# A change to a kernel

A Trainium2 kernel in raw Bass. Each change is traced through the code before it is run; then its result is given, and at the end why.

## The inputs

From the reference program:

~~~python
D_MODEL = 1024
BATCH = 1
SEQ = 256
DEPTH = 2
HEAD_DIM = 64
N_Q_HEADS = 8
N_KV_HEADS = 2
GQA_GROUP = N_Q_HEADS // N_KV_HEADS
ATTN_WIDTH = N_Q_HEADS * HEAD_DIM
KV_WIDTH = N_KV_HEADS * HEAD_DIM
QKV_COLS = ATTN_WIDTH + 2 * KV_WIDTH
CONV_WIDTH = D_MODEL - ATTN_WIDTH
IN_COLS = QKV_COLS + 3 * CONV_WIDTH
D_FF = 2752
BLOCK = 128
WINDOW = 128
N_BUCKETS = 32
MAX_DISTANCE = 128
GRID_W = 64
ROPE_THETA = 10000.0
SHORT_K = 3
HYENA_EMB = 33
HYENA_FILTER_WIDTH = 64
HYENA_MIN_DECAY = math.log(1e-2) / 0.3
HYENA_MAX_DECAY = math.log(1e-2) / 1.5
EPS = 1e-6
NEG_INF = -1e30
N_EVEN = (DEPTH + 1) // 2
N_ODD = DEPTH // 2
DA_HEADS = 4
DA_HEAD_DIM = 64
DA_WIDTH = DA_HEADS * 2 * DA_HEAD_DIM
CONV_CH = 512
CONV_WIDTH_2 = 31
SB_HEADS = 8
SB_HEAD_DIM = 64
SB_WIDTH = SB_HEADS * SB_HEAD_DIM
N_BRANCH = 3
Q_BLOCK = 128
MAX_POS_OFFSET = 1024
NEG_INF_2 = -1e30
IN_SIZES = (DA_WIDTH, DA_WIDTH, DA_WIDTH, 2 * CONV_CH, SB_WIDTH, SB_WIDTH, SB_WIDTH, N_BRANCH * D_MODEL)
def setup_inputs(seed=0):
    out = dict(first_inputs(seed))
    for name, value in second_inputs(seed + 1).items():
        if name != "x":
            out[name + "_2"] = value
    return out
def setup_inputs(seed=0):
    import zlib
    import numpy as np
    out = dict(_drawn_inputs(seed))
    spreads = {}
    factors = {'a_qk_g': 8.0,
     'a_sink': 8.0,
     'b_conv_b': 5.237,
     'c_qk_g': 8.0,
     'd_conv_b': 2.849,
     'd_f_b1': 3.05,
     'd_f_b2': 3.098,
     'd_f_b3': 3.26,
     'd_f_freq': 4.104,
     'norm_mix_g_2': 6.403,
     'qn_g_2': 8.0,
     'kn_g_2': 8.0,
     'lam_q1_2': 5.177,
     'lam_k1_2': 7.996,
     'lam_q2_2': 4.604,
     'lam_k2_2': 8.0,
     'subln_g_2': 6.625,
     'b_dw_2': 5.596,
     'conv_ln_g_2': 8.0,
     'conv_ln_b_2': 8.0,
     'b_proj_b_2': 6.734}
    for name, (base, spread) in spreads.items():
        noise = np.random.default_rng([zlib.crc32(name.encode()), seed]).standard_normal(out[name].shape)
        drawn = base * np.exp(spread * noise) if base else spread * noise
        out[name] = __import__('jax').numpy.asarray(drawn.astype(out[name].dtype))
    for name, factor in factors.items():
        out[name] = (out[name] * factor).astype(out[name].dtype)
    return out
~~~

## The kernel

This version passes the check below. Parts that the changes do not touch are left out, as marked.

~~~python
from contextlib import ExitStack
import math
import numpy as np
import concourse.bass as bass
from concourse import mybir
F32 = mybir.dt.float32
F32R = mybir.dt.float32r
I32 = mybir.dt.int32
ACT = mybir.ActivationFunctionType
ALU = mybir.AluOpType
AX = mybir.AxisListType.X
P = 128
D = 1024
KD = D // P
# ... lines 15 to 19 left out
NQ = 8
# ... lines 21 to 26 left out
TAPS = 31
EPS = 1e-6
NEG = -1e30
SECTIONS = 10
# ... lines 31 to 34 left out
RING = 6
SLAB = 2048
MODS = 3 * D
MODT = MODS // P
TOP = 8
WIDE_FROM, NARROW_FROM = 15, 31
# ... lines 41 to 45 left out
def routed_order():
# ... lines 47 to 50 left out
    first = 6
# ... lines 52 to 57 left out
ORDER = routed_order()
# ... lines 59 to 126 left out
    before = (k[:, None] < q[None, :]).astype(float).reshape(TB, P, T).transpose(1, 0, 2)
# ... lines 128 to 158 left out
class Ring:
# ... lines 160 to 165 left out
    def take(self, release):
        s = self.at
        self.at = (s + 1) % RING if s < RING else s + 1
        self.uses[s] += 1
        got = (s, 16 * self.uses[s], self.release[s])
        self.release[s] = release
        return got
def build(nc, A, out):
    ctx = ExitStack()
    with ctx:
# ... lines 176 to 181 left out
        def sem(name):
            return ctx.enter_context(nc.semaphore(name))
        ring = sb("ring", [P, RING, SLAB])
# ... lines 185 to 199 left out
        cond = sb("cond", [P, 2 * KD])
        wmod = sb("wmod", [P, 2, D])
        macc = sb("macc", [P, MODS])
# ... lines 203 to 228 left out
        sink, nsink = columns(NQ), columns(NQ)
# ... lines 230 to 253 left out
        ring_lo = rounded("ring_lo", [P, RING, SLAB], "ring")
# ... lines 255 to 258 left out
        assert place["vp"] == place["kz"] + 4 * 8 * T and place["macc"] == place["wmod"] + 4 * 2 * D
# ... lines 260 to 265 left out
        og = rounded("og", [P, 2, D], "work", 56 * T)
        tok_gate = rounded("tok_gate", [P, TB, GATHERED, 4], "axial")
        got = nc.alloc_sbuf_tensor_at("got", [P, 2, D], F32, offset=place["wmod"])
        hg = rounded("hg", [P, 2, KD * P], "macc")
        pre = nc.alloc_sbuf_tensor_at("pre", [P, 2 * T], F32, offset=place["macc"] + 4 * 2 * D)
        hidden_few = [nc.alloc_sbuf_tensor_at("hidden_few", [P, T], F32, offset=place["macc"] + 4 * (2 * D + 2 * T)), work[:, 64, :]]
        product = nc.alloc_sbuf_tensor_at("product", [P, T], F32, offset=place["macc"] + 4 * (2 * D + 3 * T))
        picks = rounded("picks", [P, 4, 4, P], "wmod")
# ... lines 274 to 293 left out
        bkt = h[:, 0:3, :].rearrange("p a t -> p (a t)")[0:32, :]
# ... lines 295 to 299 left out
        window, distance = pT_flat[0:NQ, 0:512], pT_flat[0:NQ, 512:1024]
        window_dram = nc.dram_tensor("window_scratch", [NQ, 512], F32, kind="Internal")
        gates_dram = nc.dram_tensor("gates_scratch", [DEPTH, N_EXPERTS, T], F32, kind="Internal")
        places_dram = nc.dram_tensor("places_scratch", [DEPTH, N_EXPERTS, T], F32, kind="Internal")
        rows_dram = [nc.dram_tensor(f"rows_scratch{l}", [1 + T, D], F32, kind="Internal") for l in range(DEPTH)]
        full = [sem(f"slab_full{i}") for i in range(RING + 3)]
        up_done, silu_done, gated_done, hid_done, down_done = (
            sem(n) for n in ("up_done", "silu_done", "gated_done", "hid_done", "down_done"))
        hi_done, lo_done, hid_parts, h_split = (sem(n) for n in ("hi_done", "lo_done", "hid_parts", "h_split"))
        x_done = sem("x_done")
        sums_done = sem("sums_done")
# ... lines 311 to 317 stand in the diff
        dve_step, act_step = sem("dve_step"), sem("act_step")
        cond_in, spectrum_in, table_done = (sem(n) for n in ("cond_in", "spectrum_in", "table_done"))
        consts_in, vecs_in, x_in, filter_in, masks_in, router_in, gates_out, window_out, bias_in = (
            sem(n) for n in ("consts_in", "vecs_in", "x_in", "filter_in", "masks_in", "router_in", "gates_out",
                             "window_out", "bias_in"))
        gates_in = [sem(f"gates_in{v}") for v in range(2)]
        places_in = [sem(f"places_in{v}") for v in range(2)]
        got_in = [sem(f"got_in{v}") for v in range(2)]
        sort_in, zero_row_in, rows_in, places_out, kz_cleared = (
            sem(n) for n in ("sort_in", "zero_row_in", "rows_in", "places_out", "kz_cleared"))
        order_ready = sem("order_ready")
        turned_in, hg_hi_done, hg_done = sem("turned_in"), sem("hg_hi_done"), sem("hg_done")
        pre_done, product_done, few_turned = sem("pre_done"), sem("product_done"), sem("few_turned")
        out_half, og_hi_done, og_done, spread_done, scattered = (
            sem(n) for n in ("out_half", "og_hi_done", "og_done", "spread_done", "scattered"))
        turned, columns_done, cond_done, zeroed = (sem(n) for n in ("turned", "columns_done", "cond_done", "zeroed"))
        f_mm, f_arg, f_sin, f_dec, f_sq, f_std, f_norm, f_kf = (
            sem(n) for n in ("f_mm", "f_arg", "f_sin", "f_dec", "f_sq", "f_std", "f_norm", "f_kf"))
        lam_exp = sem("lam_exp")
# ... lines 337 to 343 stand in the diff
        proj0 = 0
        taken0 = 0
# ... lines 346 to 349 left out
        for s in range(SECTIONS):
            kind = ("ffn", "ab", "ffn", "ffn", "cd", "ffn", "mix2", "moe", "mix2", "moe")[s]
            sec = {"s": s, "kind": kind, "tile0": tile0, "proj0": proj0, "taken0": taken0, "gated0": gated0,
                   "half0": half0, "split0": KD * split0,
                   "early": s in (2, 3, 5, 7, 9), "behind_mixer": s in (2, 5, 7, 9)}
            if kind == "ffn":
                ringplan.align(0 if s >= 3 else 3)
# ... lines 357 to 359 left out
                for u in range(n + 1):
                    after_up, after_down = (up_done, tile0 + 2 * u + 2), (down_done, tile0 + 2 * u + 2)
                    sec["slabs"].append([ringplan.take(after_up), ringplan.take(after_up), ringplan.take(after_down)])
# ... lines 363 to 366 left out
            elif kind == "moe":
                n = len(ORDER)
                first = 0 if ringplan.at > 3 else 3
                groups = (first, 3 - first, RING)
# ... lines 371 to 374 left out
                for u, (what, _) in enumerate(ORDER):
                    ringplan.align(groups[u % 3])
                    after_up, after_down = (up_done, tile0 + 2 * u + 2), (down_done, tile0 + 2 * u + 2)
                    sec["slabs"].append([ringplan.take(after_up), ringplan.take(after_up), ringplan.take(after_down)])
# ... lines 379 to 387 left out
                ringplan.align(groups[(n - 2) % 3] if groups[(n - 2) % 3] < RING else groups[(n - 3) % 3])
# ... lines 389 to 391 left out
            else:
# ... lines 393 to 397 left out
                for _, banks in order:
                    proj0 += banks
                    sec["slabs"].append(ringplan.take((proj_done, proj0)))
                taken0 += sum(b for _, b in order) - 4
            plan.append(sec)
        def joined(s):
            return s + 1 < SECTIONS and plan[s]["kind"] == "ffn" and plan[s + 1]["kind"] == "ffn"
# ... lines 405 to 424 left out
        def up_slab(slot, n=UNIT, ring=ring):
            return ring[:, slot, 0:KD * n].rearrange("p (k f) -> p k f", k=KD)
        def down_slab(slot, rows=P, ring=ring):
            return ring[0:rows, slot, :].rearrange("p (k f) -> p k f", k=2)
        def up_half(slot, t, m=P, ring=ring):
            return up_slab(slot, 2 * m, ring)[:, :, t * m:(t + 1) * m]
        def down_half(slot, t, rows=P, ring=ring):
            return down_slab(slot, rows, ring)[:, t, :]
        def up_hi(j, t, m=P, far=False):
            return (hi_far if far else hi)[:, 2 * j + t, 0:KD * m].rearrange("p (k f) -> p k f", k=KD)
        def unit_up(slot, low=False):
            both = (far_up_lo if low else far_up)[:, :, :] if slot == RING else (ring_lo if low else ring)[:, slot:slot + 2, :]
            return both.rearrange("p j (k f) -> p j k f", k=KD)
        def unit_down(slot, low=False):
            both = (far_down_lo[:, :] if low else far_down) if slot == RING + 2 else (ring_lo if low else ring)[:, slot, :]
# ... lines 440 to 448 left out
        def down_count(sec, u6, t, last=False):
            early = 2 if last and not joined(sec["s"]) else 0
            return u6 + (sec["half0"] + (5 + 3 * t - early))
# ... lines 452 to 464 left out
        class Signals:
            def __init__(self, prefix, totals):
                self.totals = totals
                self.sems = {n: sem(prefix + n) for n in {n: 0 for stage in totals for n in stage}}
# ... lines 469 to 479 left out
        mixing, route = Signals("x_", [AB, CD, MIX2, MIX2]), Signals("r_", [ROUTE, ROUTE])
        XS = [{"ffn": None, "ab": mixing.of(0), "cd": mixing.of(1), "mix2": mixing.of(2 + (s - 6) // 2), "moe": route.of((s - 6) // 2)}[plan[s]["kind"]]
# ... lines 482 to 496 stand in the diff
        FILTER_LOADS, SPECTRUM_LOADS = 11, 4
        block = ctx.enter_context(nc.Block())
        @block.sync
        def _(sp):
            def load(slab, dst, src):
                slot, _, release = slab
                if release is not None:
                    sp.wait_ge(*release)
                sp.dma_start(dst, src).then_inc(full[slot], 16)
            def small_loads():
                for g, rows in enumerate(GROUPS):
                    at = 0
                    for name, n in rows:
                        base, _, layer = name.partition(".")
# ... lines 511 to 527 left out
                sp.dma_start(pos_i, A["positions_2"][0].partition_broadcast(P)).then_inc(masks_in, 16)
                for l in range(DEPTH):
                    sp.dma_start(br[:, l, :], A["b_router_2"][l].partition_broadcast(P)).then_inc(masks_in, 16)
# ... lines 531 to 541 stand in the diff
                s, kind, slabs = sec["s"], sec["kind"], sec["slabs"]
                if kind == "ffn":
                    l, i = s // 3, (s % 3) // 2
                    a, b, c = slabs[0]
                    load(a, up_slab(a[0], REST), w1_dram[l, i][:, :, FFN_UNITS * UNIT:D_FF])
                    load(b, up_slab(b[0], REST), w3_dram[l, i][:, :, FFN_UNITS * UNIT:D_FF])
                    load(c, down_slab(c[0], REST_T), A["ffn_w2"][l, i, FFN_UNITS * UNIT:D_FF, :].rearrange("(k p) f -> p k f", p=REST_T))
                    w2 = A["ffn_w2"][l, i, 0:FFN_UNITS * UNIT, :].rearrange("(u k p) f -> u p k f", p=P, k=2)
                    for u in (1, 2):
                        a, b, c = slabs[u]
                        load(a, up_slab(a[0]), w1_dram[l, i][:, :, (u - 1) * UNIT:u * UNIT])
                        load(b, up_slab(b[0]), w3_dram[l, i][:, :, (u - 1) * UNIT:u * UNIT])
                        load(c, down_slab(c[0]), w2[u - 1])
                    with sp.Fori(1, FFN_UNITS // 2) as i2:
                        for v in (0, 1):
# ... lines 557 to 560 left out
                            sp.dma_start(up_slab(a), w1_dram[l, i][:, :, bass.ds(u * UNIT, UNIT)]).then_inc(full[a], 16)
                            sp.dma_start(up_slab(b), w3_dram[l, i][:, :, bass.ds(u * UNIT, UNIT)]).then_inc(full[b], 16)
                            sp.wait_ge(down_done, before)
                            sp.dma_start(down_slab(c), w2[u]).then_inc(full[c], 16)
                elif kind == "moe":
                    l = (s - 6) // 2
                    for n, (what, rank) in enumerate(ORDER):
# ... lines 568 to 576 left out
                        load(a, up_a, w1)
                        load(b, up_b, w3)
                        load(c, unit_down(c[0]), w2)
                elif kind == "mix2":
                    l = (s - 6) // 2
                    for n, c in enumerate(MIX2_ORDER):
                        load(slabs[n], up_slab(slabs[n][0]), in2_dram[l][:, :, c * UNIT:(c + 1) * UNIT])
                    for b, src in enumerate((pa_dram, pb_dram, pc_dram)):
                        for half in range(2):
                            q = slabs[28 + 2 * b + half]
                            load(q, proj_slab(q[0]), src[l][:, :, half * 512:(half + 1) * 512])
                    for c in range(4):
                        load(slabs[34 + c], up_slab(slabs[34 + c][0]), out2_dram[l][:, :, c * UNIT:(c + 1) * UNIT])
                else:
                    l = s // 3
                    for c in range(9):
                        load(slabs[c], up_slab(slabs[c][0]), in1_dram[l][:, :, c * UNIT:(c + 1) * UNIT])
                    for c in range(4):
                        load(slabs[9 + c], up_slab(slabs[9 + c][0]), out1_dram[l][:, :, c * UNIT:(c + 1) * UNIT])
            for b in range(TB):
                sp.wait_ge(out_copied, 2 * (b + 1))
                sp.dma_start(out[0, b * P:(b + 1) * P, :], h[:, 4 * b:4 * b + 4, :].rearrange("p k t -> p (k t)")).then_inc(out_stored, 16)
# ... lines 599 to 617 stand in the diff
                for n, (what, rank) in enumerate(ORDER):
                    if what not in ("wide", "narrow"):
                        continue
# ... lines 621 to 629 left out
            pool.wait_ge(zeroed, 5)
            for l in range(DEPTH):
                pool.dma_start(rows_dram[l].ap()[0:1, :], kz[0:1, 0:4, :].rearrange("p a t -> p (a t)")).then_inc(zero_row_in, 16)
# ... lines 633 to 639 stand in the diff
                if q == MADE_IN[8][0]:
                    routed_layer(0)
                    clear_keys()
                    pool.wait_ge(h_ready, KD * 9)
                if q >= 2:
                    pool.wait_ge(mod_step, q - 1)
                pool.dma_start(wmod[:, q % 2, :], w[l][k][:, at:at + D]).then_inc(mod_full[q % 2], 16)
            routed_layer(1)
        @block.tensor
        def _(pe):
            def here(slab):
                pe.wait_ge(full[slab[0]], slab[1])
# ... lines 652 to 666 left out
            def setup():
                pe.wait_ge(filter_in, 16 * FILTER_LOADS)
                for n, (w, rows) in enumerate(((fw1, 33), (fw2, 64), (fw3, 64))):
# ... lines 670 to 673 left out
                    if n == 0:
                        pe.matmul(bank[0][0:NQ, :], bkt[:, 0:NQ], bkt[:, 8:520], start=True, stop=True).then_inc(table_done, 1)
# ... lines 676 to 701 left out
            def sum_columns(n, columns, to, at=0):
                for i, j in enumerate(columns):
                    ins = pe.matmul(bank[to][:, at + i:at + i + 1], mod_sums(n)[:, j * P:(j + 1) * P], M["ones"][:, 0:1], start=True, stop=True)
                return ins
# ... lines 706 to 718 stand in the diff
            def three(o, w_hi, w_lo, x_hi, x_lo, start, stop):
                pe.matmul(o, w_hi, x_hi, start=start, stop=False, skip_group_check=True)
# ... lines 721 to 748 left out
            def down(slot, t, split, taken, rows=P, first=False, last=False):
# ... lines 750 to 752 left out
                for m in range(KD):
                    c = slice(m * P, (m + 1) * P)
                    ins = three(bank[4 + m // 2][:, (m % 2) * T:(m % 2 + 1) * T], w_hi[:, c], w[:, c], hid[0:rows, t, :], hid_lo[0:rows, t, :],
                                first and m % 2 == 0, False)
# ... lines 757 to 759 left out
            def units(sec, X):
# ... lines 761 to 766 left out
                down(slot[2], 0, first_counts(sec)[2], t0 + 1, rows, first=True)
                up(odd, 0, lambda j: up_count(sec, 6, j, 0))
                down(slot[2], 1, down_count(sec, 0, 1), t0 + 2, rows)
                def two_units(i, last):
                    tile, u6 = i * 4 + (t0 + 2), i * 12
                    pe.wait_ge(hid_done, tile)
                    up(odd, 1, lambda j: up_count(sec, u6 + 6, j, 1))
                    down(odd[2], 0, down_count(sec, u6 + 6, 0), tile + 1)
                    up(even, 0, lambda j: up_count(sec, u6 + 12, j, 0))
                    down(odd[2], 1, down_count(sec, u6 + 6, 1), tile + 2)
                    up(even, 1, lambda j: up_count(sec, u6 + 12, j, 1))
                    down(even[2], 0, down_count(sec, u6 + 12, 0), tile + 3)
                    if not last:
                        up(odd, 0, lambda j: up_count(sec, u6 + 18, j, 0))
# ... lines 781 to 786 stand in the diff
                w = up_slab(slab[0])
                if j >= 4:
# ... lines 789 to 823 left out
            def mixer1(sec, X):
# ... lines 825 to 861 left out
                for i in range(NQ):
                    if i + 1 < NQ:
# ... lines 864 to 872 left out
                value(NQ - 1)
# ... lines 874 to 881 left out
            def long_conv(s, X, taken0):
# ... lines 883 to 889 left out
                pe.wait_ge(*X("pv_done", NQ))
# ... lines 891 to 901 left out
            def mixer2(sec, X):
# ... lines 903 to 1006 left out
                last_value(7)
                pe.wait_ge(*X("lnd", 1 + CT))
# ... lines 1009 to 1015 stand in the diff
                if s == 8:
                    sum_columns(9, range(MODT // 2, MODT), 3, MODT // 2).then_inc(mod_summed, 1)
# ... lines 1018 to 1216 left out
            for b in range(TB):
                for half in range(2):
                    pe.wait_ge(x_done, 8 * (SECTIONS + 1))
# ... lines 1220 to 1223 left out
        def _(act):
# ... lines 1225 to 1229 left out
            def setup_loads():
                for n, name in enumerate(("c", "c_2")):
                    act.dma_start(cond[:, n * KD:(n + 1) * KD], A[name][0].rearrange("(p k) -> p k", p=P)).then_inc(cond_in, 16)
                act.dma_start(feat, A["k_feat"]).then_inc(filter_in, 16)
                act.dma_start(fw1, A["d_f_w1"][0]).then_inc(filter_in, 16)
                for n, name in enumerate(("d_f_b1", "d_f_b2", "d_f_b3", "d_f_freq")):
# ... lines 1236 to 1247 stand in the diff
                act.dma_start(decay, A["k_decay"]).then_inc(spectrum_in, 16)
                act.dma_start(dft, A["k_dft"]).then_inc(spectrum_in, 16)
                act.dma_start(idft, A["k_idft"]).then_inc(spectrum_in, 16)
                act.dma_start(axial[:, :, :].rearrange("p a t -> p (a t)"), A["k_axial"]).then_inc(consts_in, 16)
            def load_bias():
                act.wait_ge(window_out, 17)
                act.wait_ge(*sums("gate", 1))
                act.dma_start(bias, bass.AP(window_dram, 0, [[1, P], [512, NQ], [1, 384]])).then_inc(bias_in, 16)
# ... lines 1256 to 1275 left out
            def norm(sec):
# ... lines 1277 to 1283 left out
                if split and not sec["early"]:
# ... lines 1285 to 1288 left out
                act.activation(std[:, :], bank[2][:, 0:T], ACT.Sqrt, bias=eps, scale=1.0 / D).then_inc(std_done, 1)
                for k in range(KD):
                    act.wait_ge(scaled_done, KD * s + k + 1)
                    shift = modc[:, s % 3, k:k + 1]
                    if sec["kind"] == "ffn":
                        act.activation(hh[:, k, :], h[:, k, :], ACT.Identity, bias=shift).then_inc(h_ready, 1)
                        continue
                    act.activation(h[:, k, :], h[:, k, :], ACT.Identity, bias=shift).then_inc(h_ready, 1)
                if sec["kind"] == "ffn" and sec["early"]:
                    first_halves(sec, 2)
            def split_up(slots, t, count=None, m=P):
                for j in range(len(slots[0:2])):
                    if count is not None:
                        act.wait_ge(full[slots[j]], count(j))
                    act.activation(up_hi(j, t, m), up_half(slots[j], t, m), ACT.Copy).then_inc(hi_done, 1)
            def split_down(slot, t, freed=None, count=None, rows=P):
                if freed is not None:
                    act.wait_ge(down_done, freed)
                if count is not None:
                    act.wait_ge(full[slot], count)
# ... lines 1309 to 1318 left out
            def end_mixer(sec):
# ... lines 1320 to 1325 left out
                act.wait_ge(full[slots[1]], counts[1])
# ... lines 1327 to 1336 left out
            def units(sec, X):
# ... lines 1338 to 1346 left out
                def two_units(i, last):
                    tile = i * 4 + (t0 + 2)
                    silu_tile(0, tile)
                    split_up(even, 0, lambda j: i * 16 + slabs[2][j][1])
                    split_down(odd[2], 1, tile)
                    silu_tile(1, tile + 1)
                    split_up(even, 1)
                    split_down(even[2], 0, tile + 1, i * 16 + slabs[2][2][1])
                    silu_tile(0, tile + 2)
                    if not last:
                        split_up(odd, 0, lambda j: i * 16 + (16 + slabs[1][j][1]))
                    elif joined(sec["s"]):
                        first_halves(plan[sec["s"] + 1], 0)
                    split_down(even[2], 1, tile + 2)
                    silu_tile(1, tile + 3)
                    if last and joined(sec["s"]):
                        first_halves(plan[sec["s"] + 1], 1)
                    if not last:
                        split_up(odd, 1)
                        split_down(odd[2], 0, tile + 3, i * 16 + (16 + slabs[1][2][1]))
                with act.Fori(0, n // 2 - 1) as i:
                    two_units(i, False)
                two_units(n // 2 - 1, True)
            def take(sec, j, func=ACT.Copy, scale=1.0):
                act.wait_ge(proj_done, sec["proj0"] + j + 1)
                act.activation(tiles(2 * j, 2).rearrange("p a t -> p (a t)"), bank[4 + j % 4][:, :], func, scale=scale).then_inc(proj_taken, 1)
            def square(dst, src, done):
                act.activation(dst, src, ACT.Square).then_inc(done, 1)
            def roots(X, ms, stdn, dst, n, scale):
                for j in range(0, n, 2):
                    m = min(2, n - j)
                    act.wait_ge(*X(ms, j // 2 + 1))
                    act.activation(dst[:, j:j + m, :].rearrange("p a t -> p (a t)"), bank[j // 2][:, 0:m * T], ACT.Sqrt, bias=eps, scale=scale).then_inc(X[stdn], 1)
# ... lines 1380 to 1432 left out
            def mixer2(sec, X):
# ... lines 1434 to 1446 left out
                act.activation(std[:, :], bank[3][:, 0:T], ACT.Sqrt, bias=eps, scale=1.0 / CW).then_inc(X["lnd"], 1)
# ... lines 1448 to 1468 left out
                for t in range(CT):
                    act.wait_ge(*X("lnx", t + 1))
                    act.activation(glu[:, t, :], glu[:, t, :], ACT.Silu, bias=col("conv_ln_b_2", l * CT + t), scale=col("conv_ln_g_2", l * CT + t)).then_inc(X["lnd"], 1)
# ... lines 1472 to 1521 left out
            def routed(sec, X):
# ... lines 1523 to 1530 left out
                def split_ups(n, t):
# ... lines 1532 to 1536 left out
                    for j in range(2):
                        if t == 0:
                            act.wait_ge(full[slot + j], slabs[n][j][1])
                        act.activation(up_hi(j, t, P, n % 2), unit_up(slot)[:, j, :, t * P:(t + 1) * P], ACT.Copy).then_inc(hi_done, 1)
                def split_down(n, t):
                    slot, count, _ = slabs[n][2]
                    if n:
                        act.wait_ge(down_done, t0 + 2 * dense[dense.index(n) - 1] + t + 1)
                    act.wait_ge(full[slot], count)
# ... lines 1546 to 1562 left out
                def out_hi(n):
# ... lines 1564 to 1566 left out
                    gate = slot_gate[0:m, ORDER[n][1] - WIDE_FROM:ORDER[n][1] - WIDE_FROM + 1]
                    for half in range(2):
# ... lines 1569 to 1572 left out
                        act.activation(og[0:m, 0, half * 512:(half + 1) * 512], bank[2 + half][0:m, :], ACT.Identity, scale=gate).then_inc(og_hi_done, 1)
# ... lines 1574 to 1630 left out
            for sec, X in zip(plan, XS):
# ... lines 1632 to 1637 left out
                if s == 6:
# ... lines 1639 to 1641 left out
                    act.activation(trig[:, 0, :], trig[:, 0, :], ACT.Sin, bias=half_pi, scale=-1.0).then_inc(trig_done, 1)
# ... lines 1643 to 1652 left out
        def _(dve):
# ... lines 1654 to 1658 left out
            def wrap(dst, y, k):
# ... lines 1660 to 1664 left out
                then(dve.tensor_scalar(k, y, 1.0 / two_pi, magic, ALU.mult, ALU.add))
                then(dve.tensor_scalar(k, k, magic, None, ALU.subtract))
                for c in (c1, c2, c3):
                    then(dve.scalar_tensor_tensor(out=dst, in0=k, scalar=-c, in1=y, op0=ALU.mult, op1=ALU.add))
                    y = dst
                return dve.tensor_scalar(dst, dst, 3.1415925, -3.1415925, ALU.min, ALU.max)
            def add_mod(k):
                slot, count, _ = mod_slabs[k]
                acc, w = macc[:, 0:2 * D], ring[:, slot, :]
                dve.wait_ge(full[slot], count)
                c = cond[:, k:k + 1]
                if k == 0:
                    dve.wait_ge(cond_done, 1)
                    dve.tensor_scalar(acc, w, c, None, ALU.mult).then_inc(first_mod, 1)
                else:
                    dve.wait_ge(first_mod, k)
                    dve.scalar_tensor_tensor(out=acc, in0=w, scalar=c, in1=acc, op0=ALU.mult, op1=ALU.add).then_inc(first_mod, 1)
            mod_next = [0]
            def add_mods(count, upto):
                for q in range(mod_next[0], min(mod_next[0] + count, upto)):
                    n, k, third = mod_at(q)
                    acc, w = mod_sums(n)[:, third * D:(third + 1) * D], wmod[:, q % 2, :]
                    c = cond[:, (0 if n < 6 else KD) + k:(0 if n < 6 else KD) + k + 1]
                    dve.wait_ge(mod_full[q % 2], 16 * (q // 2 + 1))
# ... lines 1689 to 1695 stand in the diff
                dve.memset(eps, EPS).then_inc(zeroed, 1)
                dve.memset(one, 1.0).then_inc(zeroed, 1)
                dve.memset(half_pi, math.pi / 2).then_inc(zeroed, 1)
                dve.memset(kz[:, :, :], 0.0).then_inc(zeroed, 1)
                dve.memset(vp[:, :, :], 0.0).then_inc(zeroed, 1)
                add_mod(0)
                add_mod(1)
                dve.wait_ge(filter_in, 16 * FILTER_LOADS)
                for n in range(3):
                    dve.wait_ge(f_mm, 1 + n)
                    then(dve.tensor_scalar(std[0:64, :], bank[1][0:64, 0:T], fcol[0:64, n:n + 1], fcol[0:64, 3:4], ALU.add, ALU.mult))
                    wrap(fh[n], std[0:64, :], rstd[0:64, :]).then_inc(f_arg, 1)
# ... lines 1708 to 1713 stand in the diff
                dve.wait_ge(spectrum_in, 16 * SPECTRUM_LOADS)
# ... lines 1715 to 1727 stand in the diff
                    if f == 0:
                        then(dve.tensor_copy(kf[:, 4, :], src[:, :]))
                    if f == 2:
                        then(dve.tensor_copy(kf[0:1, 4, :], src[0:1, :]))
                        then(dve.tensor_copy(kf[:, 2, :], src[:, :]))
# ... lines 1733 to 1739 stand in the diff
                dve.wait_ge(columns_done, len(GROUPS))
            def more_setup():
                dve.wait_ge(masks_in, 16 * (4 + 5 * DEPTH))
                dve.tensor_scalar(nsink, sink, -1.0, None, ALU.mult).then_inc(red_done, 1)
                for l in range(DEPTH):
                    for v in range(2):
                        dve.tensor_tensor_reduce(lam_prod[:, 2 * l + v, :], lam_rows[:, l, 2 * v, :], lam_rows[:, l, 2 * v + 1, :], 1.0, 0.0,
                                                 ALU.mult, ALU.add, lsum[:, 2 * l + v:2 * l + v + 1]).then_inc(red_done, 1)
# ... lines 1748 to 1752 left out
                for l in range(DEPTH):
                    then(dve.tensor_tensor(lam[:, l:l + 1], lsum[:, 2 * l:2 * l + 1], lsum[:, 2 * l + 1:2 * l + 2], ALU.subtract))
                    then(dve.tensor_scalar(lam[:, l:l + 1], lam[:, l:l + 1], lambda_init(l), None, ALU.add))
            def take_mods(n, what, b, at=0, columns=ALL):
                if n < 6:
                    bg, ba = COLUMN[f"b_mod.{n // 3}"]
                    ba += (n % 3) * MODT
                else:
                    bg, ba = COLUMN["b_mod_2"]
                    ba += (n - 6) * MODT
                name, row = ("norm_g", n) if n < 6 else (("norm_mix_g_2", "norm_ffn_g_2")[n % 2], (n - 6) // 2)
                gg, ga = COLUMN[name]
                m, first, end = modc[:, n % 3, :], columns[0], columns[-1] + 1
                if what is not None:
                    dve.wait_ge(*sums(*what))
                then(dve.tensor_tensor(m[:, first:end], bank[b][:, at:at + end - first], vec[:, bg, ba + first:ba + end], ALU.add))
                if n < 6 and n % 3 != 1 and end == 3 * KD:
                    then(dve.tensor_scalar(m[:, 2 * KD:], m[:, 2 * KD:], 0.5, None, ALU.mult))
                if first <= KD < end:
                    then(dve.scalar_tensor_tensor(out=gain[:, n % 3, :], in0=m[:, KD:2 * KD], scalar=1.0, in1=vec[:, gg, ga + row * KD:ga + (row + 1) * KD],
                                                  op0=ALU.add, op1=ALU.mult))
            def norm(sec):
# ... lines 1775 to 1777 left out
                if sec["kind"] in ("ffn", "moe") and s and not sec["early"]:
                    first_halves(sec)
                if s == 9:
                    take_mods(9, ("all", 9), 3)
# ... lines 1782 to 1788 stand in the diff
                dve.wait_ge(rstd_done, s + 1)
                for k in range(KD):
                    dve.scalar_tensor_tensor(out=h[:, k, :], in0=x[:, k, :], scalar=gain[:, s % 3, k:k + 1], in1=rstd[:, :], op0=ALU.mult, op1=ALU.mult).then_inc(scaled_done, 1)
                    if s in (1, 3, 4, 6) and k == (1 if s == 3 else 3):
                        take_mods(s, ("gate", s), 1, 0, GATE)
                    if sec["kind"] == "ffn" and k:
                        lo_h(sec, k - 1)
                if sec["kind"] == "ffn":
                    lo_h(sec, KD - 1)
                    if sec["early"]:
                        first_halves(sec, 2)
            def lo_h(sec, k):
# ... lines 1801 to 1803 left out
                dve.scalar_tensor_tensor(out=h_lo[:, k, :], in0=h[:, k, :], scalar=modc[:, s % 3, k:k + 1], in1=hh[:, k, :],
                                         op0=ALU.add, op1=ALU.subtract).then_inc(h_split, 1)
            def add_to_x(s, k, src):
                dve.scalar_tensor_tensor(out=x[:, k, :], in0=src, scalar=modc[:, s % 3, 2 * KD + k:2 * KD + k + 1], in1=x[:, k, :],
                                         op0=ALU.mult, op1=ALU.add).then_inc(x_done, 1)
# ... lines 1809 to 1829 left out
            def hidden(t, tile, m=P, first=False):
                h3 = bank[t][0:m, T:2 * T]
                dve.wait_ge(silu_done, tile + 1)
                if not first:
# ... lines 1834 to 1837 left out
                dve.tensor_tensor(hid_lo[0:m, t, :], hid_full[0:m, t, :], hid[0:m, t, :], ALU.subtract).then_inc(hid_done, 1)
            def units(sec):
# ... lines 1840 to 1853 stand in the diff
                        hidden(t, tile + (2 * v + t))
                        add_mods(min(mods, 1), steps_to)
                    tile_done(0, 0)
                    lo_up(even, 0, lambda j: up_count(sec, u6 + 12, j, 0))
                    lo_down(odd[2], 1, down_count(sec, u6 + 6, 1))
                    add_mods(mods - 1, steps_to)
                    tile_done(0, 1)
                    lo_up(even, 1, lambda j: up_count(sec, u6 + 12, j, 1))
                    lo_down(even[2], 0, down_count(sec, u6 + 12, 0))
                    add_mods(mods - 1, steps_to)
                    tile_done(1, 0)
                    if not last:
                        lo_up(odd, 0, lambda j: up_count(sec, u6 + 18, j, 0))
                    elif joined(s):
                        first_halves(plan[s + 1], 0)
                    lo_down(even[2], 1, down_count(sec, u6 + 12, 1, last))
                    add_mods(mods - 1, steps_to)
                    tile_done(1, 1)
                    if last and joined(s):
                        first_halves(plan[s + 1], 1)
                    if not last:
                        lo_up(odd, 1, lambda j: up_count(sec, u6 + 18, j, 1))
                        lo_down(odd[2], 0, down_count(sec, u6 + 18, 0))
                        add_mods(mods - 1, steps_to)
                if n // 2 - 1 > UNROLLED:
# ... lines 1879 to 1884 stand in the diff
            def add_sums(sec, ended):
                s = sec["s"]
                banks0 = 3 * sum(plan[r]["kind"] in ("ffn", "moe") for r in range(s))
# ... lines 1888 to 1902 left out
            def rope(X, n, cos, sin, tmp1, tmp2):
                dve.wait_ge(*X("qn", n))
                for j in range(0, n, 2):
# ... lines 1906 to 1910 left out
                    then(dve.tensor_tensor(q, tmp1[:, 0:m, :], tmp2[:, 0:m, :], ALU.add))
            def conv3(dst, src, w, n_w, b, t):
                then(dve.tensor_scalar(dst, src, col(w, n_w + t), col(b, t), ALU.mult, ALU.add))
                then(dve.scalar_tensor_tensor(out=dst[:, 1:T], in0=src[:, 0:T - 1], scalar=col(w, t), in1=dst[:, 1:T], op0=ALU.mult, op1=ALU.add))
                then(dve.scalar_tensor_tensor(out=dst[:, 0:T - 1], in0=src[:, 1:T], scalar=col(w, 2 * n_w + t), in1=dst[:, 0:T - 1], op0=ALU.mult, op1=ALU.add))
            def mixer1(sec, X):
# ... lines 1917 to 1919 left out
                add_mods(MIX1_FIRST, MADE_IN[s][1])
# ... lines 1921 to 1941 left out
                def divide(i):
                    dve.wait_ge(*X("p_done", 2 * (i + 1)))
                    d, r = den[:, 2 * (i % 2):2 * (i % 2) + 2], rden[:, 2 * (i % 2):2 * (i % 2) + 2]
                    if ab:
                        dve.wait_ge(*X("es", i + 1))
                        then(dve.tensor_tensor(d, d, esink[:, 2 * (i % 2):2 * (i % 2) + 2], ALU.add))
# ... lines 1948 to 1958 left out
                for i in range(NQ):
                    if i + 1 < NQ:
                        top(i + 1)
                    divide(i)
                    add_mods(1, MADE_IN[s][1])
                    if ab and i >= 6:
                        dve.wait_ge(proj_taken, sec["taken0"] + 9)
                        conv_tile(2 * (i - 6))
                        if i == 7:
                            take_mods(s + 1, ("all", s + 1), 5)
# ... lines 1969 to 1976 left out
                if not ab:
                    dve.wait_ge(*X("uf", 4))
                    tmp = four(RS1)
                    for j in range(2):
# ... lines 1981 to 1987 left out
                        dve.tensor_tensor(prod[:, 2 + j, :], tmp[:, 2, :], tmp[:, 3, :], ALU.add).then_inc(X["prod"], 1)
                    take_mods(s + 1, ("all", s + 1), 7)
                    for t in range(CT):
                        dve.wait_ge(*X("y", 2 * (t // 2) + 2))
                        then(dve.scalar_tensor_tensor(out=work[:, SQ1 + t, :], in0=U[:, 4 + t, :], scalar=col("d_skip", t),
                                                      in1=bank[4 + t // 2][:, (t % 2) * T:(t % 2 + 1) * T], op0=ALU.mult, op1=ALU.add))
# ... lines 1994 to 2016 left out
            def mixer2(sec, X):
                s, l = sec["s"], (sec["s"] - 6) // 2
                first, second, third = MIX2_STEPS[s]
# ... lines 2020 to 2039 left out
                for n, j in enumerate(range(TAPS - 1, -1, -1)):
                    shift = TAPS - 1 - j
# ... lines 2042 to 2060 left out
                for t in range(CT):
                    dve.scalar_tensor_tensor(out=glu[:, t, :], in0=bank[2][:, 0:T], scalar=-1.0 / CW, in1=glu[:, t, :], op0=ALU.mult, op1=ALU.add).then_inc(X["csub"], 1)
# ... lines 2063 to 2104 left out
                def soft(i):
# ... lines 2106 to 2114 left out
                    dve.scalar_tensor_tensor(out=m, in0=z, scalar=0.0, in1=tail, op0=ALU.max, op1=ALU.add).then_inc(X["pre"], 1)
# ... lines 2116 to 2118 left out
                for i in range(8):
                    lb = pb[:, 2 + i % 2]
                    dve.wait_ge(*X("suf", i + 1))
                    dve.tensor_tensor(lb.rearrange("p b t -> p (b t)"), lb.rearrange("p b t -> p (b t)"), bank[2][:, :], ALU.add).then_inc(X["arg"], 1)
# ... lines 2123 to 2226 left out
            def place_tokens(X):
# ... lines 2228 to 2231 left out
                dve.tensor_scalar(at, at, -1.0, None, ALU.add).then_inc(X["placed"], 1)
# ... lines 2233 to 2244 left out
            def keep_slots(X):
# ... lines 2246 to 2249 left out
                dve.tensor_tensor(slot_gate[:, :], found[:, :, 2], slot_gate[:, :], ALU.add).then_inc(X["slots"], 1)
            def routed(sec, X):
# ... lines 2252 to 2295 left out
                def out_lo(n):
# ... lines 2297 to 2299 left out
                    gate = slot_gate[0:m, ORDER[n][1] - WIDE_FROM:ORDER[n][1] - WIDE_FROM + 1]
# ... lines 2301 to 2382 left out
    arrays, A = {}, {}
# ... lines 2384 to 2386 left out
        A[name] = nc.dram_tensor("in_" + name, a.shape, mybir.dt.from_np(a.dtype), kind="ExternalInput").ap()
# ... lines 2388 to 2391 left out
~~~

## The check

Each version is built for the chip and then run in the instruction-level simulator with its race detector on. The run must end, and the outputs must be finite and agree with the reference within bounds. A version can fail by a data race, a semaphore race, a deadlock, NaN or inf, wrong values, a read of memory that it has not written, or a refusal by the build. The simulator fills memory that was never written with NaN and refuses most reads of bytes that still belong to an earlier tile. The race detector takes semaphore waits and drains, with what follows from them, as order. Queue order serves between TensorE's matmuls and transposes, except in the row-tile case below; on another engine it does not order a compute instruction's write after an earlier compute instruction's read, whatever the distance. It also counts as data races, when nothing orders them, two engines on one PSUM bank and 32-partition quadrant, reads included; two matmuls from different row tiles of one tiling mode into one bank and quadrant; and two Pool instructions in which different Q7 cores both read or both write the same 16 partitions, the cores being counted from each operand's start partition. A wait on an engine's compute instruction covers its earlier compute instructions. Most reads of SBUF or PSUM bytes last written under another tensor's name are refused, padding included.

## Change 1, to the kernel above

~~~diff
--- before.py
+++ after.py
@@ -311,7 +311,6 @@
         mod_full = [sem(f"mod_full{i}") for i in range(2)]
         mod_step, mod_summed = sem("mod_step"), sem("mod_summed")
         first_mod = sem("first_mod")
-        first_gate, gate_scaled = sem("first_gate"), sem("gate_scaled")
         sq_done, ms_done, std_done, rstd_done, scaled_done, h_ready = (
             sem(n) for n in ("sq_done", "ms_done", "std_done", "rstd_done", "scaled_done", "h_ready"))
         proj_done, proj_taken = sem("proj_done"), sem("proj_taken")
@@ -337,7 +336,6 @@
         red_done, trig_done, gates_turned = sem("red_done"), sem("trig_done"), sem("gates_turned")
         out_turned, out_copied, out_stored = (sem(n) for n in ("out_turned", "out_copied", "out_stored"))
         ringplan = Ring()
-        gate_slabs = [ringplan.take((first_gate, k + 2)) for k in range(0, KD, 2)]
         mod_slabs = [ringplan.take((first_mod, k + 1)) for k in range(KD)]
         plan = []
         tile0 = 0
@@ -482,15 +480,20 @@
               for s in range(SECTIONS)]
         MOD_STEPS = 3 * KD
         def mod_at(q):
+            if q < KD:
+                return 0, q, 2
+            q -= KD
             return 1 + q // MOD_STEPS, q % MOD_STEPS // 3, q % 3
+        def steps_of(n):
+            return KD + MOD_STEPS * n
         def mod_sums(n):
             return mod_work if n in (1, 4, 6) else macc
         SHIFT, SCALE, GATE, ALL = range(0, KD), range(KD, 2 * KD), range(2 * KD, 3 * KD), range(0, 3 * KD)
-        SUMS = [("all", 0), ("scale", 1), ("shift", 1), ("gate", 1), ("all", 2), ("scale", 3), ("shift", 3), ("gate", 3),
+        SUMS = [("first", 0), ("gate", 0), ("scale", 1), ("shift", 1), ("gate", 1), ("all", 2), ("scale", 3), ("shift", 3), ("gate", 3),
                 ("scale", 4), ("shift", 4), ("gate", 4), ("all", 5), ("scale", 6), ("shift", 6), ("gate", 6), ("all", 7), ("all", 8), ("all", 9)]
         def sums(what, n):
             return mod_summed, SUMS.index((what, n)) + 1
-        MADE_IN = {0: (0, 36), 1: (36, 48), 2: (48, 72), 3: (72, 108), 4: (108, 120), 5: (120, 156), 6: (156, 192), 8: (192, 216)}
+        MADE_IN = {0: (0, 44), 1: (44, 56), 2: (56, 80), 3: (80, 116), 4: (116, 128), 5: (128, 164), 6: (164, 200), 8: (200, 224)}
         MIX1_FIRST = 5
         MIX2_STEPS = {6: (12, 6, 6), 8: (8, 6, 6)}
         SMALL_LOADS = sum(2 if n in HALF_ROWS else 1 for g in GROUPS for n, _ in g)
@@ -531,11 +534,8 @@
                     for v, name in enumerate(("lam_q1_2", "lam_k1_2", "lam_q2_2", "lam_k2_2")):
                         sp.dma_start(lam_rows[:, l, v, :], A[name][l].partition_broadcast(P)).then_inc(masks_in, 16)
             mod_rows = A["w_mod"][0].rearrange("(p k) m -> p k m", p=P)
-            for k in range(0, KD, 2):
-                q = gate_slabs[k // 2]
-                load(q, down_slab(q[0]), mod_rows[:, k:k + 2, 2 * D:3 * D])
             for k in range(KD):
-                if k == RING - 4:
+                if k == RING:
                     small_loads()
                 load(mod_slabs[k], ring[:, mod_slabs[k][0], :], mod_rows[:, k, 0:2 * D])
             for sec in plan:
@@ -599,19 +599,6 @@
             sp.wait_ge(out_stored, 16 * TB)
         @block.gpsimd
         def _(pool):
-            pool.wait_ge(cond_done, 2)
-            for k in range(KD):
-                slot, count, _ = gate_slabs[k // 2]
-                pool.wait_ge(full[slot], count)
-                w, acc, c = down_slab(slot)[:, k % 2, :], macc[:, 2 * D:3 * D], cond[:, k:k + 1]
-                if k == 0:
-                    pool.tensor_scalar(acc, w, c, 1.0, ALU.mult, ALU.mult).then_inc(first_gate, 1)
-                else:
-                    pool.tensor_scalar(wmod[:, k % 2, :], w, c, 1.0, ALU.mult, ALU.mult).then_inc(gate_scaled, 1)
-                    pool.wait_ge(gate_scaled, k)
-                    pool.wait_ge(first_gate, k)
-                    pool.tensor_tensor(acc, acc, wmod[:, k % 2, :], ALU.add).then_inc(first_gate, 1)
-            pool.wait_ge(first_gate, KD)
             def routed_layer(l):
                 pool.wait_ge(rows_in, 32 * (l + 1))
                 pool.wait_ge(*XS[7 + 2 * l]("slots", 1))
@@ -633,7 +620,7 @@
             pool.wait_ge(zero_row_in, 16 * DEPTH)
             wm1 = A["w_mod"].rearrange("l (p k) m -> l k p m", p=P)
             wm2 = A["w_mod_2"].rearrange("l (p k) m -> l k p m", p=P)
-            for q in range(MOD_STEPS * (SECTIONS - 1)):
+            for q in range(steps_of(SECTIONS - 1)):
                 n, k, third = mod_at(q)
                 w, l, i = (wm1, n // 3, n % 3) if n < 6 else (wm2, (n - 6) // 2, n % 2)
                 at = i * MODS + third * D
@@ -706,13 +693,12 @@
             def sum_mods(n, to=3):
                 if n == 0:
                     pe.wait_ge(first_mod, KD)
-                    pe.wait_ge(first_gate, KD)
                     pe.wait_ge(columns_done, len(GROUPS))
                 else:
-                    pe.wait_ge(mod_step, MOD_STEPS * n)
-                sum_columns(n, ALL, to).then_inc(mod_summed, 1)
+                    pe.wait_ge(mod_step, steps_of(n))
+                sum_columns(n, range(0, 2 * KD) if n == 0 else ALL, to).then_inc(mod_summed, 1)
             def sum_first(n):
-                pe.wait_ge(mod_step, MOD_STEPS * n)
+                pe.wait_ge(mod_step, steps_of(n))
                 sum_columns(n, SCALE, 0).then_inc(mod_summed, 1)
                 sum_columns(n, SHIFT, 3).then_inc(mod_summed, 1)
                 sum_columns(n, GATE, 1).then_inc(mod_summed, 1)
@@ -781,6 +767,9 @@
                     down(even[2], 1, down_count(sec, u6 + 12, 1, last), tile + 4, last=last)
                 with pe.Fori(0, n // 2 - 1) as i:
                     two_units(i, False)
+                if s == 0:
+                    pe.wait_ge(mod_step, KD)
+                    sum_columns(0, GATE, 3).then_inc(mod_summed, 1)
                 two_units(n // 2 - 1, True)
             def linear(slab, j, taken0, by_token=False, ready=None, halves=(0, 1), heads=None):
                 here(slab)
@@ -1009,7 +998,7 @@
                 project(1, 0, glu, (0, 1))
                 if s == 8:
                     pe.wait_ge(*X("o_taken", 8))
-                    pe.wait_ge(mod_step, MOD_STEPS * 9)
+                    pe.wait_ge(mod_step, steps_of(9))
                     sum_columns(9, range(0, MODT // 2), 3)
                 project(1, 1, glu, (0, 1))
                 pe.wait_ge(*X("o_taken", 8))
@@ -1236,12 +1225,12 @@
                     act.dma_start(fcol[0:64, n:n + 1], A[name][0].rearrange("(p o) -> p o", o=1)).then_inc(filter_in, 16)
                 act.dma_start(fw2, A["d_f_w2"][0]).then_inc(filter_in, 16)
                 act.dma_start(fw3, A["d_f_w3"][0]).then_inc(filter_in, 16)
+                act.dma_start(bkt[:, 0:NQ], A["rel_table"]).then_inc(filter_in, 16)
+                act.dma_start(bkt[:, 8:520], A["k_bucket"]).then_inc(filter_in, 16)
+                act.dma_start(window, A["k_window"]).then_inc(filter_in, 16)
                 act.wait_ge(cond_in, 32)
                 for n in range(2):
                     act.activation(cond[:, n * KD:(n + 1) * KD], cond[:, n * KD:(n + 1) * KD], ACT.Silu).then_inc(cond_done, 1)
-                act.dma_start(bkt[:, 0:NQ], A["rel_table"]).then_inc(filter_in, 16)
-                act.dma_start(bkt[:, 8:520], A["k_bucket"]).then_inc(filter_in, 16)
-                act.dma_start(window, A["k_window"]).then_inc(filter_in, 16)
                 act.dma_start(mats[:, :, :].rearrange("p a c -> p (a c)"), A["k_mats"]).then_inc(consts_in, 16)
                 act.dma_start(xin, A["x"][0].rearrange("(b p) d -> p b d", p=P)).then_inc(x_in, 16)
                 act.dma_start(fw4, A["d_f_w4"][0]).then_inc(spectrum_in, 16)
@@ -1689,7 +1678,7 @@
                     if k == 0:
                         dve.tensor_scalar(acc, w, c, None, ALU.mult).then_inc(mod_step, 1)
                     else:
-                        dve.wait_ge(mod_step, q - 2)
+                        dve.wait_ge(mod_step, q if n == 0 else q - 2)
                         dve.scalar_tensor_tensor(out=acc, in0=w, scalar=c, in1=acc, op0=ALU.mult, op1=ALU.add).then_inc(mod_step, 1)
                     mod_next[0] = q + 1
             def setup():
@@ -1708,6 +1697,8 @@
                     if n == 0:
                         dve.wait_ge(table_done, 1)
                         dve.tensor_tensor(distance, bank[0][0:NQ, :], window, ALU.add).then_inc(window_out, 1)
+                    if n < 2:
+                        add_mod(2 + n)
                 for k in range(KD):
                     dve.wait_ge(turned, 2 * (k // 2 + 1))
                     dve.tensor_copy(x[:, k, :], bank[4 + k // 2][:, (k % 2) * T:(k % 2 + 1) * T]).then_inc(x_done, 1)
@@ -1715,13 +1706,13 @@
                 for r in range(4):
                     dve.wait_ge(f_mm, 4 + r)
                     dve.tensor_tensor(fk[:, r, :], bank[2 + r % 2][:, :], decay[:, r, :], ALU.mult).then_inc(f_dec, 1)
-                add_mod(2)
+                add_mod(4)
                 dve.wait_ge(f_std, 1)
                 then(dve.reciprocal(frecip, froot))
                 for r in range(4):
                     dve.wait_ge(f_sq, r + 1)
                     dve.tensor_tensor(fk[:, r, :], fk[:, r, :], frecip, ALU.mult).then_inc(f_norm, 1)
-                add_mod(3)
+                add_mod(5)
                 for f in range(4):
                     dve.wait_ge(f_mm, 9 + f)
                     src = bank[2 + f % 2]
@@ -1733,7 +1724,8 @@
                         dve.memset(kf[0:1, 2, :], 0.0).then_inc(f_kf, 1)
                     else:
                         dve.tensor_copy(kf[:, f, :], src[:, :]).then_inc(f_kf, 1)
-                    add_mod(4 + f)
+                    if f < 2:
+                        add_mod(6 + f)
                 dve.wait_ge(turned, KD + 1)
                 for g, rows in enumerate(GROUP_ROWS):
                     dve.tensor_copy(vec[:, g, 0:rows], bank[g // 4][:, (g % 4) * P:(g % 4) * P + rows]).then_inc(columns_done, 1)
@@ -1782,7 +1774,7 @@
                 dve.wait_ge(std_done, s + 1)
                 dve.reciprocal(rstd[:, :], std[:, :]).then_inc(rstd_done, 1)
                 if s == 0:
-                    take_mods(0, ("all", 0), 3)
+                    take_mods(0, ("first", 0), 3, 0, range(0, 2 * KD))
                 if s in (1, 3, 4, 6):
                     take_mods(s, ("scale", s), 0, 0, SCALE)
                     take_mods(s, ("shift", s), 3, 0, SHIFT)
@@ -1840,14 +1832,17 @@
                 s, t0, n, slabs = sec["s"], sec["tile0"], sec["units"], sec["slabs"]
                 m = REST_T
                 slot, odd, even = ([q[0] for q in slabs[v]] for v in range(3))
+                UNROLLED = 4
+                steps_to = MADE_IN[s][1] if s in MADE_IN else 0
+                early = 2 if s == 0 else 0
                 hidden(0, t0, m, first=not t0)
+                add_mods(early, steps_to)
                 lo_up(odd, 0, lambda j: up_count(sec, 6, j, 0))
                 lo_down(slot[2], 1, down_count(sec, 0, 1), m)
                 hidden(1, t0 + 1, m, first=not t0)
+                add_mods(early, steps_to)
                 lo_up(odd, 1, lambda j: up_count(sec, 6, j, 1))
                 lo_down(odd[2], 0, down_count(sec, 6, 0))
-                UNROLLED = 4
-                steps_to = MADE_IN[s][1] if s in MADE_IN else 0
                 def two_units(i, last, mods=0):
                     tile, u6 = i * 4 + (t0 + 2), i * 12
                     def tile_done(v, t):
@@ -1879,6 +1874,8 @@
                     with dve.Fori(0, n // 2 - 1 - UNROLLED) as i:
                         two_units(i, False)
                 for i in range(n // 2 - 1 - UNROLLED, n // 2):
+                    if s == 0 and i == n // 2 - 1:
+                        take_mods(0, ("gate", 0), 3, 0, GATE)
                     two_units(i, i == n // 2 - 1, 2 if steps_to else 0)
                 add_mods(MOD_STEPS, steps_to)
                 add_sums(sec, t0 + 2 * n + 2)
~~~

### Trace

1. The diff, in order:
 - `first_gate` and `gate_scaled` go. So do the four `gate_slabs`, and `mod_slabs` now take the first eight ring places.
 - `mod_at` gives q 0..7 to (0, q, 2), and `steps_of(n)` is 8+24n. `SUMS` gets ("first",0) and ("gate",0). `MADE_IN` shifts by 8.
 - SP drops the gate loads and calls `small_loads` at k==6.
 - Pool drops its gate arithmetic (macc[:,2D:3D], wmod) and loops over `steps_of(9)` = 224 steps.
 - PE: `sum_mods(0)` sums only columns 0..2KD. In section 0 a gate sum into bank 3 comes between the Fori and the last `two_units`.
 - ACT: three small loads move ahead of the cond Silu.
 - DVE: the wait in `add_mods` becomes q for n==0. The `add_mod` calls move. Section 0 gets `early` steps, and the gate take comes before the last pair.

2. Ring. Slots 0..5 take slabs 0..5 with no release. Slabs 6 and 7 reuse slots 0 and 1 after first_mod 1 and 2. DVE runs add_mod 0,1, then 2,3 in the filter loop (n<2), then 4, 5, and 6,7 at f=0,1: eight calls. Could `small_loads` at k==6 block what slab 6 needs? Its place is before slab 6's own wait, and add_mod(0) needs only slab 0, cond and nothing from `small_loads`. For k>0, `first_mod >= k` orders each read-modify-write.

3. Moved ACT loads. bkt and window still count into `filter_in`, whose total stays 11 in an unchanged constant. DVE add_mod(0) waits cond_done 1; `cond_in` 32 precedes the Silu. The later loads do not depend on it.

4. Removed pool waits: cond_done 2, full of the gate slabs, gate_scaled, first_gate. Could wmod now be filled too early? Pool still executes `pool.wait_ge(zeroed, 5)` and the `zero_row_in` wait, then issues q=0 and q=1 into wmod[0] and wmod[1]. From q=2, `mod_step >= q-1` says DVE has consumed q-2, the former user of that buffer. Reader side: `mod_full[q%2] >= 16*(q//2+1)`. At most one DMA is outstanding per buffer, so the counts hold. `w[l][k]` with n=0 gives l=0, i=0, at=2D, the gate columns.

5. Accumulation order. Gate steps all hit macc[:,2D:3D], hence the wait on q: step q needs steps 0..q-1 complete, as `mod_step >= q` says. For n>=1 the previous step with the same third is q-3, complete at mod_step q-2. At q=11 (n=1, k=1, third 0) the partner is q=8, complete at 9 = q-2. Correct.

6. PE first sum. It waits first_mod 8 and columns_done, reads macc[:,0:2D], and writes bank 3 columns 0..15. DVE takes with ("first",0), index 0, so mod_summed 1. Gate is index 1, mod_summed 2, matching PE's second increment before sum 1. `take_mods` with GATE has end==3KD, so the 0.5 factor lands once, on columns 2KD onward; `first <= KD < end` is false, so `gain` is not rewritten.

7. Section 0 geometry. A slab of 2048 over KD=8 gives UNIT=256; D_FF=2752 gives ten whole units and a rest of 192. So n=10 and n//2-1=4. On DVE `4 > UNROLLED` is false, and the range is i=0..4, all with mods=2. PE runs i=0..3 in the Fori, then the gate sum, then i=4.

8. DVE step count. `early` gives 2+2, q=0..3. A non-last `two_units` makes four `tile_done` steps and four `mods - 1` steps, eight in all. Thus i=0 does q 4..11, i=1 12..19, i=2 20..27, and i=3 28..35. The gates finish in i=0 (q=7), so PE's wait on mod_step 8 is met and no deadlock arises there.

9. Question: does a later step overwrite the gate sums before PE reads them? n=1 is q 8..31, and `mod_sums(1)` is mod_work. n=2 starts at q=32, and `mod_sums(2)` is macc. For q=34: 34-8=26, 26//24=1, so n=2, k=0, third=2. That is `dve.tensor_scalar(acc, w, c, None, ALU.mult)` onto macc[:,2D:3D], a plain overwrite of exactly the gate accumulator.

10. When it runs: the steps of i=3 are 28 (tile 0,0), 29, 30 (0,1), 31, 32 (1,0), 33, 34 (1,1), 35. So q=34 follows `hidden` of the last tile of i=3. The gate take that waits on mod_summed stands at `i == n // 2 - 1`, i=4, after q=34 in DVE's own program.

11. What could order PE's read before it? Before q=34 DVE waits for silu_done of that tile, the operand-split signals and mod_full. The silu comes from PE's `up(even, 1...)`, inside PE's i=3. PE's i=3 ends with `down(even[2], 1, ..., tile + 4)`, which needs the hid_done that DVE gives just before q=34; only after that `down` come `pe.wait_ge(mod_step, KD)` and the gate matmuls. The DMA of q=34 waits only on mod_step 33. With k==0 the branch has no mod_step wait, and no mod_summed wait lies between the take of "first" and the gate take. No chain leads from the PE gate read to the DVE write.

12. Does the opposite order hold, write before read? PE waits only for mod_step 8, so neither direction is ordered. As the Trainium skill's overview states, engines run in parallel and synchronize only through semaphores. If DVE gets there first, the gate would also be replaced by one n=2 product.

13. The n=2 writes at q=32, 33 go to macc[:,0:2D], read by PE's first sum; DVE has waited for mod_summed 1 in `take_mods(0, ("first", 0), ...)`. That part closes. In section 0, bank 3 was emptied by DVE before `h_split` let PE on, and `hidden` and `down` use banks 0, 1 and 4..7.

14. The other totals: section 8 begins at 200 = 8+24*8, and 164+36=200, consistent with `MADE_IN`. Nothing printed fails earlier in setup. The unordered pair in step 11 (PE reads macc[:,2D:3D], DVE q=34 writes it) holds on every schedule, so the race detector is expected to report it in section 0, before any wrong value reaches an output.

Verdict before the run: it fails with a data race (chance of passing: 5 in 100).

### Result

The version failed with a data race.

~~~text
RaceCondition: Single-core race (core 0)
READ(macc) without proper synchronization with prior op WRITE(macc) which is DVE instruction #230, but this READ is only synchronized with DVE instructions through #229.
Prior Instruction I-26015 : DVE TensorScalarPtr wait:S[mod_full0]>=288 out=[dt.float32@macc_set+2048:[[3072, 128], [1, 1024]]] in=[dt.float32@wmod_set:[[2048, 128], [1, 1024]], dt.float32@cond_set:[[16, 128], [1, 1]]] op0=AluOpType.mult reverse0=False op1=AluOpType.bypass reverse1=False apply_transpose=False is_tensor_scalar_addr=False is_scalar_tensor_tensor=False is_tensor_tensor_scan=False negate_second_output=False  update:S[mod_step]++1
Current Instruction I-4684 :  PE Matmult wait:S[mod_step]>=8 out=[dt.float32@bank3_set:[[512, 128], [1, 1]]] in=[dt.float32@mats_set+256:[[1024, 128], [1, 1]], dt.float32@macc_set+2048:[[3072, 128], [1, 128]]] start_tensor_calc=True stop_tensor_calc=True tile_size=(128, 128) tile_position=(0, 0) 
~~~

## Trying a fix

Steps 9 to 12 found it. The prior write waits `mod_full0` at 288, which is 16*(34//2+1), so it is q=34 onto macc+2048; the PE Matmult waits only `mod_step` at 8. A repair must hold q 32 and later until the `("gate", 0)` wait.

~~~diff
--- before.py
+++ after.py
@@ -1834,5 +1834,5 @@
                 slot, odd, even = ([q[0] for q in slabs[v]] for v in range(3))
                 UNROLLED = 4
-                steps_to = MADE_IN[s][1] if s in MADE_IN else 0
+                steps_to = steps_of(1) if s == 0 else MADE_IN[s][1] if s in MADE_IN else 0
                 early = 2 if s == 0 else 0
                 hidden(0, t0, m, first=not t0)
@@ -1877,4 +1877,5 @@
                     if s == 0 and i == n // 2 - 1:
                         take_mods(0, ("gate", 0), 3, 0, GATE)
+                        steps_to = MADE_IN[s][1]
                     two_units(i, i == n // 2 - 1, 2 if steps_to else 0)
                 add_mods(MOD_STEPS, steps_to)
~~~

DVE now stops at q=31 until `take_mods` has waited for the second `mod_summed`, so q=34 follows the PE read. PE reaches that sum from hid_done, operand splits and eight mod steps, all issued before the take, so no cycle appears. The last pair does q 32 to 39, and the closing `add_mods` reaches 44. Pool's loads wait only on steps already made. The remaining risk is a second fault behind this one, in lines left out. Chance of passing: 82 in 100.

The patched version passed the check.

The run confirms that holding later steps until the gate take is enough for the check; no chip run was made. The patch cures the fault. "A repair must hold q 32 and later" is too strong: q 32 and 33 touch only the first 2D columns, so a cap at 34 would do by the code. Their overlap with pair i = 3 is given up. "The last pair does q 32 to 39" is false: four `tile_done` steps and three others end at 38, and the closing call makes 39 to 43.

## Why change 1 failed

A wait for `mod_step` 8 orders PE's read after the eight gate steps, and sets nothing between that read and a later writer of `macc`. The overview page says that engines are ordered only by semaphores, so a chip could sum an overwritten accumulator, giving wrong gates (not run). Before the change, `take_mods(0, ("all", 0), 3)` waited for all of section 0's sums in the norm, ahead of that section's steps.

The trace in hindsight. The forecast was right and by the real cause. Steps 9 to 11 decided it, and step 12 names the PE wait that the message prints. Step 11's claim of no other chain rests partly on left-out lines; the message settles it.

To carry over. When a sum's reading is moved later while steps for following sums run ahead, count the steps that the writing engine makes before its own wait for that sum, and see whether one of them reuses the same accumulator; a lower-bound wait on the step counter does not hold back later writers.
